# A change to a kernel

A Trainium2 kernel in raw Bass. Each change is traced through the code before it is run; then its result is given, and at the end why.

## The inputs

From the reference program:

~~~python
D_MODEL = 1024
BATCH = 1
SEQ = 512
DEPTH = 2
DEC_BATCH = 8
DEC_SEQ = 4
PAST_LEN = 256
PAGE_SIZE = 128
N_EVEN = (DEPTH + 1) // 2
N_ODD = DEPTH // 2
RET_HEADS = 4
RET_DK = 128
RET_DV = 128
RET_CHUNK = 128
RET_THETA = 10000.0
SG_GROUPS = 4
SG_CH = 128
SG_CHUNK = 128
RET_W = RET_HEADS * RET_DK
SG_W = SG_GROUPS * SG_CH
EVEN_IN = 4 * RET_W + 2 * SG_W
EVEN_OUT = RET_HEADS * RET_DV + SG_W
NSA_HEADS = 16
NSA_KV = 4
HEAD_DIM = D_MODEL // NSA_HEADS
NSA_REP = NSA_HEADS // NSA_KV
NSA_Q_W = NSA_HEADS * HEAD_DIM
NSA_KV_W = 6 * NSA_KV * HEAD_DIM
ODD_IN = NSA_Q_W + NSA_KV_W + 3 * NSA_HEADS
CMP_LEN = 32
CMP_STRIDE = 16
SEL_BLK = 64
SEL_TOPK = 16
SEL_QBLK = 64
WINDOW = 512
WIN_BLK = 128
ROPE_DIM = HEAD_DIM // 4
ROPE_THETA = 500000.0
ATTN_SCALE = HEAD_DIM ** -0.5
D_FF = ((8 * D_MODEL // 3 + 127) // 128) * 128
CONV_W = 3
EPS = 1e-6
NEG = -1e30
FORCE = 1e9
kernel_name = 'retnet_gmlp_nsa_convffn_hybrid_step'
~~~

The reference program's inputs, by name, type and shape:

~~~text
x_prompt: float32 [1, 512, 1024]
x_sample: float32 [8, 4, 1024]
state_ret: float32 [1, 8, 4, 128, 128]
cache_cmp: float32 [1, 20, 128, 2, 4, 64]
cache_sel: float32 [1, 20, 128, 2, 4, 64]
state_win: float32 [1, 8, 256, 2, 4, 64]
state_ffn: float32 [2, 8, 2, 5632]
page_table: int32 [8, 2]
norm_mix_pre: float32 [2, 1024]
norm_mix_post: float32 [2, 1024]
norm_ffn_pre: float32 [2, 1024]
norm_ffn_post: float32 [2, 1024]
e_w_in: float32 [1, 1024, 3072]
e_w_out: float32 [1, 1024, 1024]
e_sg_ln_g: float32 [1, 512]
e_sg_ln_b: float32 [1, 512]
e_sg_w: float32 [1, 4, 128, 128]
e_sg_b: float32 [1, 4, 128]
o_w_in: float32 [1, 1024, 2608]
o_w_out: float32 [1, 1024, 1024]
o_pe_k: float32 [1, 32, 64]
o_pe_v: float32 [1, 32, 64]
o_phi_k: float32 [1, 32, 64, 64]
o_phi_v: float32 [1, 32, 64, 64]
f_w_in: float32 [2, 1024, 5632]
f_conv_w: float32 [2, 3, 5632]
f_conv_b: float32 [2, 5632]
f_w_out: float32 [2, 2816, 1024]
~~~

## The kernel

This version passes the check below. Parts that the changes do not touch are left out, as marked.

~~~python
from contextlib import ExitStack
import numpy as np
import concourse.bass as bass
from concourse import mybir
F32 = mybir.dt.float32
F32R = mybir.dt.float32r
ALU = mybir.AluOpType
ACT = mybir.ActivationFunctionType
AX_X = mybir.AxisListType.X
P = 128
D = 1024
DC = D // P
SEQ, DB, DS = 512, 8, 4
NS = DB * DS
T = NS + SEQ
TH = T // 2
TQ = T // 4
NT = 1 + SEQ // P
# ... lines 19 to 34 left out
UNIT = 2048
# ... lines 36 to 119 left out
E_IN, E_OUT, F0 = 0, 12, 16
# ... lines 121 to 139 left out
def build_program(nc, a, o):
    with ExitStack() as ctx:
# ... lines 142 to 156 left out
        xT = sb("xT", [P, DC, T])
# ... lines 158 to 160 left out
        raw = sb("raw", [P, 2, UNIT])
        wH, wL = sb("wH", [P, 2, UNIT], F32R), sb("wL", [P, 2, UNIT], F32R)
# ... lines 163 to 167 left out
        gains = sb("gains", [P, DC, 8])
# ... lines 169 to 186 left out
        sqf = [conv[:, 0, 0:T], conv[:, 1, 0:T]]
        sqm_t = sb("sqm", [P, 2, T], at=R0 + DC * T * 4)
        sqm = [sqm_t[:, 0, :], sqm_t[:, 1, :]]
        place["at"] = R0
        qT, kT = sb("qT", [P, RH, T]), sb("kT", [P, RH, T])
        vN, svn = sb("vN", [P, NT, 512]), sb("svn", [P, NT, 512])
        silu_g, uT = sb("silu_g", [P, RH, T]), sb("uT", [P, RH, T])
# ... lines 194 to 199 left out
        cosE = sb("cosE", [P, T])
        sin_at = place["at"]
        sinE, swp = sb("sinE", [P, T]), sb("swp", [P, T])
# ... lines 203 to 213 left out
        xsE = sb("xsE", [P, DC, NS], at=st_at)
# ... lines 215 to 219 left out
        gin = sb("gin", [8, D])
        xn = sb("xn", [P, NT, D])
        xsum, xroot, xrec = sb("xsum", [P, NT]), sb("xroot", [P, NT]), sb("xrec", [P, NT])
        place["at"] = R0 + (DC + 2) * T * 4
# ... lines 224 to 238 left out
        gT = sb("gT", [48, T], at=O1)
# ... lines 240 to 247 left out
        qT0 = sb("qT0", [P, R, SEQ], at=HL_AT + 4 * T * 4)
# ... lines 249 to 257 left out
        spare = raw[:, O_OUT % 2, :].rearrange("p (e q c) -> p e q c", e=2, q=NPG)
# ... lines 259 to 266 left out
        yout = sb("yout", [P, NT, D], at=R0 + DC * T * 4 + 64)
        gemm = [ctx.enter_context(nc.psum_tensor(f"gemm{n}", [P, 2, 512], F32)) for n in range(2)]
        misc = ctx.enter_context(nc.psum_tensor("misc", [P, 4, 512], F32))
        b4, b5, b6, b7 = (misc[:, n, :] for n in range(4))
# ... lines 271 to 277 left out
        def token_bank(u, t):
            return gemm[(FIRST_CHUNK[u] + t - 1) % 2][:, (t - 1) // 2, :]
# ... lines 280 to 283 left out
        raw_ready = [sem("raw_ready0"), sem("raw_ready1")]
        hi_ready, lo_ready = sem("hi_ready"), sem("lo_ready")
# ... lines 286 to 288 left out
        h_hi, h_ready, ht_ready = sem("h_hi"), sem("h_ready"), sem("ht_ready")
        sq_ready, sq_used = sem("sq_ready"), sem("sq_used")
        root_ready, rec_ready, rstd_ready = sem("root_ready"), sem("rec_ready"), sem("rstd_ready")
        x_ready, y_scaled = sem("x_ready"), sem("y_scaled")
        pe_c, act_c, dve_c, pool_c = sem("pe_chain"), sem("act_chain"), sem("dve_chain"), sem("pool_chain")
        loads, x_in = sem("first_loads"), sem("x_in")
        ident_in = sem("ident_in")
        consts = sem("consts_set")
        x_pooled, POOLED_AFTER = consts, 3
        xt_turned, xt_ready, gain_ready = sem("xt_turned"), sem("xt_ready"), sem("gain_ready")
# ... lines 299 to 305 stand in the diff
        cmp_done, cmp_ev, vct_turned = sem("cmp_done"), sem("cmp_ev"), sem("vct_turned")
        e_in = sem("e_in")
        gate_turned, gate_ready, gates_s, gates_sev = sem("gate_turned"), sem("gate_ready"), sem("gates_s"), sem("gates_sev")
        ln_var, ln_root, svn_ready = sem("ln_var"), sem("ln_root"), sem("svn_ready")
        swapped, roped = sem("swapped"), sem("roped")
        k_turned, k_ready, in_done, in_ready, qd_ready = sem("k_turned"), sem("k_ready"), sem("in_done"), sem("in_ready"), sem("qd_ready")
        o_done, o_ev, st_done, st_ready = sem("o_done"), sem("o_ev"), sem("st_done"), sem("st_ready")
# ... lines 313 to 320 left out
        x_rooted, x_scaled, xs_hi = hroot, hrec, ln_root
# ... lines 322 to 347 left out
        tile_in = [x_in, phi_in, row_first[2], out_stored, page_sp[1]]
# ... lines 349 to 362 left out
        def sample_heads(z):
            j, g2 = z // 2, z % 2
            half = slice(64 * g2, 64 * g2 + 64)
            src = gemm[1][half, :, :].rearrange("p a (b j g r n) -> p (a b) j g r n", b=4, j=2, g=2, n=DS)
# ... lines 367 to 382 left out
        def unit_source(u):
            kind, layer, n, _ = UNITS[u]
            s = u % 2
            if kind == "odd_out":
                w = a["o_w_out"][0].rearrange("(j g r d) n -> j g d r n", j=2, g=2, r=R)
                for j in range(2):
                    for g2 in range(2):
                        yield (raw[64 * g2:64 * g2 + 64, s, 1024 * j:1024 * j + 1024].rearrange("p (r n) -> p r n", r=R),
                               w[j, g2, :, :, 256 * n:256 * n + 256])
            elif kind in ("even_tok", "odd_tok"):
                columns, part = n
                w = {"even_tok": a["e_w_in"], "odd_tok": a["o_w_in"]}[kind][0]
                yield (raw[:, s, :].rearrange("p (k n) -> p k n", k=DC // 2),
                       w[512 * part:512 * part + 512, columns:columns + 512].rearrange("(k p) n -> p k n", p=P))
            elif kind in ("even_in", "even_out"):
                w = {"even_in": a["e_w_in"], "even_out": a["e_w_out"]}[kind][0]
                yield raw[:, s, :].rearrange("p (k n) -> p k n", k=DC), w[:, 256 * n:256 * n + 256].rearrange("(k p) n -> p k n", p=P)
            elif kind == "odd_in":
                width = 48 if n == 10 else 256
                yield (raw[:, s, :].rearrange("p (k n) -> p k n", k=DC)[:, :, 0:width],
# ... lines 403 to 410 left out
        landed, total = [], [0, 0]
        for u in range(len(UNITS)):
            total[u % 2] += 16 * {"ffn_in": 2, "odd_out": 4}.get(UNITS[u][0], 1)
            landed.append(total[u % 2])
# ... lines 415 to 426 left out
        def _(sp):
            sp.dma_start(ident[:, :], a["ident"]).then_inc(ident_in, 16)
            sp.dma_start(xin[0:NS, 0, :], a["x_sample"].rearrange("b s d -> (b s) d")).then_inc(x_in, 16)
            for t in range(1, NT):
                sp.dma_start(xin[:, t, :], a["x_prompt"][0][P * (t - 1):P * t, :]).then_inc(tile_in[t], 16)
            def load_unit(u):
# ... lines 433 to 436 left out
                for dst, src in unit_source(u):
                    sp.dma_start(dst, src).then_inc(raw_ready[u % 2], 16)
            def load_ffn(layer):
                for half in range(2):
# ... lines 441 to 443 left out
                    def load_in(slot, i):
                        for ab in range(2):
                            sp.dma_start(raw[:, slot, :].rearrange("p (k n) -> p k n", k=DC)[:, :, P * ab:P * ab + P],
                                         w_in[:, :, i + (ab * 2 * FH + half * FH), :]).then_inc(raw_ready[slot], 16)
# ... lines 448 to 455 left out
                    with sp.Fori(0, DC // 2) as t:
                        for z in range(2):
                            slot = (u1 + z) % 2
                            sp.wait_ge(lo_ready, t * 2 + (u1 + z - 1))
                            sp.dma_start(raw[:, slot, 0:FH * P].rearrange("p (k n) -> p k n", k=FH),
                                         w_out[:, :, t * 2 + z, :]).then_inc(raw_ready[slot], 16)
# ... lines 462 to 472 left out
            for ab in range(2):
                sp.dma_start(raw[:, F0 % 2, :].rearrange("p (k n) -> p k n", k=DC)[:, :, P * ab:P * ab + P],
                             a["f_w_in"][0].rearrange("(k p) (c n) -> p k c n", p=P, n=P)[:, :, ab * 2 * FH, :]).then_inc(raw_ready[F0 % 2], 16)
# ... lines 476 to 480 left out
            for sem_ in qk_ev:
                sp.wait_ge(sem_, 6)
# ... lines 483 to 501 left out
        def _(pe):
            order = Order(pe, pe_c)
            def turn(out, in_, sem_=None, k=P, base=0):
                ins = pe.transpose(out, in_, ident[base:base + k, base:base + k])
                if sem_ is not None:
                    order(ins, sem_)
                return ins
# ... lines 509 to 515 left out
            def feature_chunk(u, j, nk, xh, xl, fill=None, ks=None, m=P, act_from=None, part_of=(0, None)):
# ... lines 517 to 520 left out
                for n_k, k in list(enumerate(ks or range(nk)))[part_of[0]:part_of[1]]:
# ... lines 522 to 526 left out
                    wh, wl = wH[:, u % 2, at:at + m], wL[:, u % 2, at:at + m]
                    for part, (w, x) in enumerate(((wh, xh), (wh, xl), (wl, xh))):
                        for n in range(2):
                            ins = pe.matmul(gemm[c % 2][0:m, n, 0:TH], w, x[:, k, n * TH:(n + 1) * TH],
# ... lines 531 to 533 left out
            def token_products(u, k, t):
                ts, at = tile_start(t), (k % 4) * 512
                wh, wl = wH[:, u % 2, at:at + 512], wL[:, u % 2, at:at + 512]
# ... lines 537 to 540 left out
            def sample_products(u, xs):
                part = token_part(u)
                if part == 0 and u != E_IN:
                    pe.wait_ge(sample_ev, SAMPLES_AFTER + parts_before(u) // 2)
                if parts_before(u) in (0, 1, 4, 5):
                    pe.wait_ge(xs_ready, XS_AFTER + (part + 2 if u >= O_IN else 1))
                for q in range(4):
                    ins = pe.matmul(b4[32 * q:32 * q + 32, :], xs[:, 4 * part + q, :], raw[:, u % 2, q * 512:(q + 1) * 512],
                                    start=(part == 0), stop=(part == 1))
                order(ins, sample_read)
            def token_unit(u, xs, fill=None):
# ... lines 552 to 559 left out
                if fill is not None:
                    for t in range(3, 5):
                        take_bank(c0 + t - 1, True)
                    for k in ks:
                        pe.wait_ge(h_ready, DC * fill + k + 1)
                        if u == E_IN:
                            if k < 3:
                                pe.wait_ge(x_scaled, NT + k + 1)
                            else:
# ... lines 569 to 577 stand in the diff
                    return
                for t in range(1, NT):
                    if part == 0 and t >= 3:
                        take_bank(c0 + t - 1, True)
                    for k in ks:
                        ins = token_products(u, k, t)
                    if part:
                        order(ins, gemm_done)
                    elif t == 2:
# ... lines 587 to 589 left out
            def first_pair(u, fill):
# ... lines 591 to 593 left out
                for k in range(DC):
                    pe.wait_ge(h_ready, DC * fill + k + 1)
                    for j in range(2):
                        at = k * 256 + j * P
                        wh, wl = wH[:, u % 2, at:at + P], wL[:, u % 2, at:at + P]
                        for part, (w, x) in enumerate(((wh, hH), (wh, hL), (wl, hH))):
                            for z in range(2):
                                ins = pe.matmul(gemm[(c + j) % 2][:, z, 0:TH], w, x[:, k, z * TH:(z + 1) * TH],
# ... lines 602 to 606 left out
            def square_sum(n, m, sq):
# ... lines 608 to 610 left out
                for q in range(4):
                    ins = pe.matmul(b4[32 * q:32 * q + 32, 0:TQ], mean_d[:, :], sq[m % 2][:, q * TQ:(q + 1) * TQ],
                                    start=(m == 0), stop=(m == DC - 1))
                order(ins, sq_used)
            def next_norm(n, sq):
                stay_busy(12)
                for m in range(DC):
                    square_sum(n, m, sq)
                    stay_busy(1 if m < DC - 1 else 6)
                spread_rstd(n)
                stay_busy(10)
# ... lines 622 to 625 left out
                                    start=True, stop=True)
                order(ins, rstd_ready)
            def stay_busy(count, bank=None):
                for _ in range(count):
                    pe.matmul((b7 if bank is None else bank)[:, 0:P], ident[:, :], ident[:, :], start=True, stop=True)
            pe.wait_ge(ident_in, 16)
            stay_busy(20)
# ... lines 633 to 663 stand in the diff
            def retention_scores(c):
                lo, hi = chunk_cols(c)
                pe.wait_ge(roped, 8)
                if c:
                    pe.wait_ge(s0_ready, c)
                for h in range(RH):
                    turn(b4[:, h * P:(h + 1) * P], kT[:, h, lo:hi], k_turned if h == RH - 1 else None)
# ... lines 671 to 673 left out
            def retention_values(c):
# ... lines 675 to 686 left out
                for h in range(RH):
                    ins = pe.matmul(b7[:, h * P:(h + 1) * P], kN[:, h, :], vN[:, c + 1, h * P:(h + 1) * P], start=True, stop=True)
                order(ins, st_done)
            def sample_scores():
                pe.wait_ge(roped, 8)
                for h in range(RH):
                    turn(b6[0:NS, h * P:(h + 1) * P], kT[:, h, 0:NS], kns_turned if h == RH - 1 else None)
                for h in range(RH):
                    ins = pe.matmul(b7[0:NS, h * NS:(h + 1) * NS], kT[:, h, 0:NS], qT[:, h, 0:NS], start=True, stop=True)
# ... lines 696 to 709 left out
            def sample_states(h):
                pe.wait_ge(vb_ready, h + 1)
                for bb, bank in enumerate((b4, b5)):
# ... lines 713 to 726 left out
            def gate_weights():
                pe.wait_ge(e_in, E_LOADS)
                for g in range(4):
                    turn(b7[:, g * P:(g + 1) * P], sgw[:, g, :], gate_turned if g == 3 else None)
                pe.wait_ge(gate_ready, 1)
                for g in range(4):
                    ins = pe.matmul(b5[0:NS, g * NS:(g + 1) * NS], row_of_s[:, :],
                                    wmT[0:4, g, 0:4].unsqueeze(1).to_broadcast([4, DB, 4]), start=True, stop=True)
                order(ins, gates_s)
            for n in range(12):
                u = E_IN + n
                if n:
                    unit(u)
                if n < 4:
                    token_unit(u, xsE, 0 if n == 0 else None)
                else:
                    for j in range(2):
# ... lines 744 to 750 left out
                        elif n >= 8:
                            retention_values(n - 8)
                            sample_states(n - 8)
                        elif n == 4 and j == 0:
# ... lines 755 to 759 left out
            for h in range(RH):
                pe.wait_ge(hsq, h + 1)
                for q in range(4):
                    ins = pe.matmul(gemm[last % 2][32 * q:32 * q + 32, 0, 0:TQ], mean_k[:, h, :], hsqs[h % 2][:, q * TQ:(q + 1) * TQ],
# ... lines 764 to 770 left out
            pe.wait_ge(hrec, X_SCALED + 1)
            for h in range(RH):
                if h >= 2:
                    pe.wait_ge(ret_ready, h - 1)
                for q in range(4):
                    ins = pe.matmul(misc[:, 2 * (h % 2) + q // 2, (q % 2) * TQ:(q % 2 + 1) * TQ],
                                    ident[:, 32 * q + h:32 * q + h + 1].to_broadcast([P, P]), kT[:, 1, 0:TQ], start=True, stop=True)
# ... lines 778 to 849 left out
            def ffn(layer, fill, n):
                first = F0 if layer == 0 else F1
                for half in range(2):
# ... lines 853 to 869 left out
                    with pe.Fori(0, FH // 2) as t:
                        for z in range(2):
# ... lines 872 to 879 left out
                            turn(b7[0:64, 0:P], tail[:, (e0 + i - 1) % 2, :]).then_inc(tail_turned, 1)
# ... lines 881 to 915 left out
            def turn_rows():
                pe.wait_ge(o_ropes, 1)
                pe.wait_ge(sample_ev, SAMPLES_AFTER + 4)
# ... lines 919 to 1023 left out
            for n in range(N_UNITS + LAG + 1):
# ... lines 1025 to 1028 left out
                if n < N_UNITS:
                    if n % 36 == 0:
                        for sem_ in qk_ev:
                            pe.wait_ge(sem_, 3 + 3 * (n // 36))
# ... lines 1033 to 1068 left out
            for z in range(4):
                turn(misc[:, 2, z * NS:(z + 1) * NS], kvN[0:NS, 0, (2 * (z // 2) + 2) * 256 + (z % 2) * P:(2 * (z // 2) + 2) * 256 + (z % 2 + 1) * P],
                     kn_turned if z == 3 else None, k=NS)
            for b in range(DB):
                for j in range(2):
                    ins = pe.matmul(gemm[0][64 * j:64 * j + 64, 0, b * NCS:(b + 1) * NCS], qS[:, b, j, :, :], kcs[:, b, j, :], start=True, stop=True)
# ... lines 1075 to 1081 left out
            for b in range(DB):
                turn(gemm[1][0:2 * NCS, b // 4, (b % 4) * P:(b % 4 + 1) * P], cpb[:, b, :, :].rearrange("p j m -> p (j m)"),
                     z_turned if b == DB - 1 else None)
            for b in range(DB):
# ... lines 1086 to 1089 left out
                for br in range(2):
# ... lines 1091 to 1094 left out
                    for kt in range(3):
                        w = P if kt < 2 else NS
                        turn(misc[0:w, 2 + br, kt * P:(kt + 1) * P], prs[:, b % 2, br, kt * P:kt * P + w], ps_turned if kt == 2 else None)
                if b + 1 < DB:
                    sample_scores(b + 1)
                else:
                    stay_busy(6, gemm[0][:, 0, :])
# ... lines 1102 to 1118 left out
            stay_busy(2, gemm[0][:, 0, :])
            turn_outputs(DB - 1)
            stay_busy(12, gemm[0][:, 0, :])
# ... lines 1122 to 1126 left out
            stay_busy(16, gemm[0][:, 0, :])
            for m in range(DC):
                chunk_added(pe, FINAL_POST, m)
                for half in range(2):
# ... lines 1131 to 1134 left out
                    for z, t in enumerate(tiles):
                        w = NS if t == 0 else P
                        turn(misc[0:w, 3 * (n % 2), z * P:(z + 1) * P],
                             xT[:, m, tile_start(t):tile_start(t) + w], out_turned if z == len(tiles) - 1 else None)
                if m < DC - 2:
                    stay_busy(2, gemm[0][:, 0, :])
        @block.scalar
        def _(act):
            order = Order(act, act_c)
            def activate(out, in_, func, sem_=None, **kw):
                order(act.activation(out, in_, func, **kw), sem_)
            def split_hi(u):
                if u >= LAST_UNIT:
                    return
                act.wait_ge(raw_ready[u % 2], landed[u])
                if u - 2 in TOKEN_UNITS and token_part(u - 2) == 0:
                    act.wait_ge(part_done, PARTS_AFTER + parts_before(u - 2) // 2 + 1)
                elif u >= 2:
                    act.wait_ge(gemm_done, FIRST_CHUNK[u - 1])
                activate(unit_view(wH, u), unit_view(raw, u), ACT.Copy, hi_ready)
# ... lines 1155 to 1158 left out
            def root(n):
# ... lines 1160 to 1162 left out
                activate(rq[:, :], b4[:, 0:TQ], ACT.Sqrt, root_ready, bias=eps[:, 0:1])
            def fill_hi(fill, k, src, first=0):
                if k == first and fill:
                    act.wait_ge(gemm_done, FIRST_CHUNK[FILL_AFTER[fill]])
                activate(hH[:, k, :], src, ACT.Copy, h_hi)
# ... lines 1168 to 1171 left out
            def chunk_ready(c):
                act.wait_ge(gemm_done, c + 1)
                return gemm[c % 2]
            def load_root():
                activate(root_probe[:, :], eps[:, 0:1], ACT.Sqrt)
            act.wait_ge(consts, 3)
            load_root()
            for t in range(NT):
                rows = NS if t == 0 else P
                act.wait_ge(tile_in[t], 16)
# ... lines 1182 to 1200 stand in the diff
            meet(act, order, 0)
            for n in range(12):
                u = E_IN + n
                split_hi(u + 1)
                if n in (0, 1, 2):
                    continue
                what = UNITS[u][2] if n > 3 else None
                for j in range(UNITS[u][3]):
                    c = FIRST_CHUNK[u] + j
                    if n > 3 and what < 4:
# ... lines 1211 to 1214 left out
                        activate(halves(swp[0:64, :]), ps[64:128, :, 0:TH], ACT.Copy)
                        activate(halves(swp[64:128, :]), ps[0:64, :, 0:TH], ACT.Copy, swapped)
                    elif n == 3:
                        chunk_ready(c)
                        activate(vN[:, j + 1, :], token_bank(u, j + 1), ACT.Copy, evacuated[c % 2])
# ... lines 1220 to 1222 left out
                    elif what in (6, 7):
                        activate(halves(silu_g[:, 2 * (what - 6) + j, :]), chunk_ready(c)[:, :, 0:TH], ACT.Silu, evacuated[c % 2])
            load_root()
            c = FIRST_CHUNK[E_IN + 9] + 1
# ... lines 1227 to 1237 left out
            activate(kT[:, 0, 0:TQ], gemm[(FIRST_CHUNK[E_OUT] - 1) % 2][:, 0, 0:TQ], ACT.Sqrt, hroot, bias=eps[:, 0:1])
# ... lines 1239 to 1242 left out
            def take_pages(first):
                if first == DB * NPG - 2:
                    act.wait_ge(pe_clear, 2)
                    act.wait_ge(pe_turned, 2)
                    for g2 in range(2):
                        activate(cT[:, :, :, g2, 2 * DB, 0:2], b7[:, 0:32].rearrange("p (z h s) -> p z s h", z=2, h=2), ACT.Copy, pe_ev if g2 else None)
                for n in (first, first + 1):
                    b, z = n // 2, n % 2
                    act.wait_ge(page_turned, n + 1)
                    for g2 in range(2):
                        activate(cT[:, z, :, g2, 0:2 * DB, :].rearrange("p s (j b) u -> p j s b u", j=2)[:, :, :, b, :],
                                 misc[:, 1 + n % 2, :].rearrange("p (j g u s) -> p g j s u", j=2, g=2, s=8)[:, g2], ACT.Copy, page_ev if g2 else None)
            def take_blocks(z):
                ps = gemm[1][:, 0, :] if z else b7
                act.wait_ge(cmp_done, z + 1)
                activate(pe_bias[:, z:z + 1], ps[:, 2 * DB * NCS:2 * DB * NCS + 1], ACT.Copy, bias_ev)
# ... lines 1259 to 1262 left out
            def take_rows(layer):
                for b in range(3):
                    act.wait_ge(rows_turned, 3 * layer + b + 1)
                    w = min(4, FH - 4 * b)
                    activate(rows_t[:, 4 * b:4 * b + w, :], misc[:, 3 - b, 0:w * P].rearrange("p (i r) -> p i r", i=w), ACT.Copy, rows_ev)
            def project_out(first, n):
                for i in range(4):
# ... lines 1270 to 1272 left out
                    for j in range(2):
# ... lines 1274 to 1277 left out
                        activate(halves(y[:, m, :]), chunk_ready(c)[:, :, 0:TH], ACT.Copy, evacuated[c % 2])
# ... lines 1279 to 1285 left out
            def next_squares(n, post, sq):
                for m in range(DC):
                    chunk_added(act, post, m)
                    square(n, m, xT[:, m, :], sq)
                root(n)
            def ffn(layer, n):
# ... lines 1292 to 1295 left out
                for half in range(2):
                    for i in range(FH):
                        u, e = first + half * (FH + DC) + i, (2 * layer + half) * FH + i
                        U = up[e % 2]
                        for j in range(2):
# ... lines 1301 to 1305 left out
                            activate(U[:, j, 0:6 * DB].rearrange("p (b r) -> p b r", b=DB)[:, :, 2:6],
                                     ps[:, 0, 0:NS].rearrange("p (b r) -> p b r", b=DB), ACT.Copy)
                            activate(U[:, j, 50:50 + TH - NS], ps[:, 0, NS:TH], ACT.Copy)
                            activate(U[:, j, 50 + TH - NS:UW], ps[:, 1, 0:TH], ACT.Copy, evacuated[c % 2])
# ... lines 1310 to 1417 left out
            def take_in(n):
                j, z = TURNS[n]
                act.wait_ge(qk_turned, n + 1)
                activate(qTs[j][:, z, :] if z < R else (ksT, kwT)[z - R][:, j, :], misc[:, 2 + n % 2 if n < 6 else 3, :], ACT.Copy, qk_ev[0])
# ... lines 1422 to 1436 left out
            def take_keys(b):
                for br in range(2):
# ... lines 1439 to 1442 left out
                    activate(kTs[:, b % 2, br, :, 0:PAST], misc[:, br, :].rearrange("p (j t) -> p j t", j=2), ACT.Copy, ks_ev)
# ... lines 1444 to 1451 left out
            for slot in range(2):
                activate(kTs[:, slot, :, :, PAST:KW], misc[:, 2, 0:4 * NS].rearrange("p (e j t) -> p e j t", e=2, j=2), ACT.Copy, kn_ev)
# ... lines 1454 to 1458 left out
            activate(cpTs[:, :, :], gemm[1][0:2 * NCS, :, :].rearrange("p a (b e) -> p (a b) e", b=4), ACT.Copy, z_ev)
            for b in range(DB):
# ... lines 1461 to 1465 left out
                activate(pTs[:, :, 0:2, :], misc[:, 2:4, 0:2 * P].rearrange("p e (k q) -> p e k q", k=2), ACT.Copy, ps_ev)
                activate(pTs[0:NS, :, 2, :], misc[0:NS, 2:4, 2 * P:3 * P], ACT.Copy, ps_ev)
# ... lines 1468 to 1470 left out
            for z in range(4):
                dst, src = sample_heads(z)
                activate(dst(hH), src, ACT.Copy, o_hi)
# ... lines 1474 to 1479 left out
            for n in range(2 * DC):
                m, half = n // 2, n % 2
                act.wait_ge(out_turned, n + 1)
                if half == 0:
                    activate(yout[0:NS, 0, m * P:(m + 1) * P], misc[0:NS, 0, 0:P], ACT.Copy)
                    activate(yout[:, 1, m * P:(m + 1) * P], misc[:, 0, P:2 * P], ACT.Copy, out_ev)
                else:
                    activate(yout[:, 2:5, m * P:(m + 1) * P], misc[:, 3, 0:3 * P].rearrange("p (t f) -> p t f", t=3), ACT.Copy, out_ev)
        @block.vector
        def _(dve):
            order = Order(dve, dve_c)
            def split_lo(u):
                if u >= LAST_UNIT:
                    return
                dve.wait_ge(hi_ready, u + 1)
                order(dve.tensor_tensor(unit_view(wL, u), unit_view(raw, u), unit_view(wH, u).bitcast(F32), ALU.subtract), lo_ready)
# ... lines 1496 to 1504 left out
            def norm_fill(n, fill, xs=None):
                rec(n)
                for k in range(DC + 1):
                    if k < DC:
                        order(dve.scalar_tensor_tensor(halves(y[:, k, :]), halves(xT[:, k, :]), gains[:, k, NORM_GAIN[n]:NORM_GAIN[n] + 1],
                                                       RS, ALU.mult, ALU.mult), ht_ready)
                    if k:
                        fill_lo(fill, k - 1, y[:, k - 1, :])
                    if xs is not None and k in (4, 8):
                        order(dve.tensor_copy(xs[:, k - 4:k, :], y[:, k - 4:k, 0:NS]), xs_ready)
            def residual(n):
                rec(n)
                for k in range(DC + 1):
                    if k < DC:
                        order(dve.scalar_tensor_tensor(halves(y[:, k, :]), halves(y[:, k, :]), gains[:, k, NORM_GAIN[n]:NORM_GAIN[n] + 1],
                                                       RS, ALU.mult, ALU.mult), y_scaled)
                    if k and k - 1 not in POOLED:
                        dve.wait_ge(y_scaled, DC * (n // 2) + k)
                        order(dve.tensor_tensor(xT[:, k - 1, :], xT[:, k - 1, :], y[:, k - 1, :], ALU.add), x_ready)
                order.wait()
                dve.wait_ge(x_pooled, POOLED_AFTER + len(POOLED) * (n // 2 + 1))
            def scale_tile(t):
                rows = NS if t == 0 else P
                dve.wait_ge(x_rooted, t + 1)
                order(dve.reciprocal(xrec[0:rows, t:t + 1], xroot[0:rows, t:t + 1]))
                order.wait()
# ... lines 1531 to 1561 stand in the diff
            def gate_weights():
                dve.wait_ge(gate_turned, 1)
                order(dve.tensor_tensor(wmT[:, :, :], by4(b7), tril[:, :].unsqueeze(1).to_broadcast([P, 4, P]), ALU.mult), gate_ready)
                dve.wait_ge(gates_s, 1)
                order(dve.tensor_tensor(wmS[:, :, :], b5[0:NS, 0:4 * NS].rearrange("p (g i) -> p g i", g=4),
                                        same_s[:, :].unsqueeze(1).to_broadcast([NS, 4, NS]), ALU.mult), gates_sev)
            def layer_norm():
                dve.wait_ge(e_in, E_LOADS)
                allx = svn[:, :, :].rearrange("p t (g c) -> p (t g) c", g=4)
                def per_group(row):
                    return lns[:, row, :].unsqueeze(2).to_broadcast([P, 4 * NT, P])
# ... lines 1573 to 1575 left out
                order(dve.tensor_scalar(lns[:, 0, :], lns[:, 3, :], -1.0 / P, None, ALU.mult))
                order.wait()
                order(dve.tensor_tensor(allx, allx, per_group(0), ALU.add))
                split_lo(E_IN + 3)
                for t in range(NT):
                    order.wait()
                    order(dve.tensor_tensor(lnt[:, :], svn[:, t, :], svn[:, t, :], ALU.mult))
# ... lines 1583 to 1585 left out
            def layer_norm_scaled():
                allx = svn[:, :, :].rearrange("p t (g c) -> p (t g) c", g=4)
                def per_group(row):
                    return lns[:, row, :].unsqueeze(2).to_broadcast([P, 4 * NT, P])
# ... lines 1590 to 1592 left out
                order(dve.tensor_tensor(allx, allx, per_group(3), ALU.mult))
                for op, vec in ((ALU.mult, lng), (ALU.add, lnb)):
                    order.wait()
                    order(dve.tensor_tensor(svn[:, :, :], svn[:, :, :], vec[:, :].unsqueeze(1).to_broadcast([P, NT, 512]), op),
                          svn_ready if vec is lnb else None)
            def rope(c, what, j):
# ... lines 1599 to 1602 left out
                order(dve.scalar_tensor_tensor(halves(dst[:, h, :]), gemm[c % 2][:, :, 0:TH], scale, halves(cosE[:, :]),
                                               ALU.mult, ALU.mult), evacuated[c % 2])
                order(dve.scalar_tensor_tensor(swp[:, :], swp[:, :], scale, sinE[:, :], ALU.mult, ALU.mult))
                order.wait()
                order(dve.tensor_tensor(dst[:, h, :], dst[:, h, :], swp[:, :], ALU.add), roped)
            def retention_scores(c):
# ... lines 1609 to 1612 left out
                order(dve.tensor_tensor(kN[:, :, :], by4(b4), kdec[:, 0:4].unsqueeze(2).to_broadcast([P, 4, P]), ALU.mult), k_ready)
                order(dve.tensor_tensor(qd[:, :, :], qT[:, :, lo:hi], qdec[:, :, :], ALU.mult), qd_ready)
                dve.wait_ge(in_done, c + 1)
                order(dve.tensor_tensor(inner[:, :, :], by4(b5), decay[:, :, :], ALU.mult), in_ready)
            def retention_values(c):
# ... lines 1618 to 1621 left out
                if c == 0:
                    order(dve.tensor_copy(st[:, :, :], by4(b7)), st_ready)
                else:
                    for h in range(RH):
                        order(dve.scalar_tensor_tensor(st[:, h, :], st[:, h, :], float(GAMMA[h] ** P), b7[:, h * P:(h + 1) * P],
                                                       ALU.mult, ALU.add), st_ready if h == RH - 1 else None)
            def sample_scores():
                dve.wait_ge(kns_turned, 1)
                order(dve.tensor_tensor(kNs[:, :, :], by4(b6[0:NS, :]), kdec[0:NS, 4:8].unsqueeze(2).to_broadcast([NS, 4, P]), ALU.mult), ks_ready)
                order(dve.tensor_tensor(qds[:, :, :], qT[:, :, 0:NS], qdecs[:, :, :], ALU.mult), qds_ready)
                dve.wait_ge(ins_done, 1)
                order(dve.tensor_tensor(inner_s[:, :, :], b7[0:NS, 0:4 * NS].rearrange("p (h i) -> p h i", h=4), decs[:, :, :], ALU.mult), ins_ready)
            def sample_outputs(h):
# ... lines 1635 to 1638 left out
                order(dve.tensor_tensor(vB[:, :, :], vN[0:NS, 0, h * P:(h + 1) * P].unsqueeze(1).to_broadcast([NS, DB, P]),
                                        batch_of[:, :].unsqueeze(2).to_broadcast([NS, DB, P]), ALU.mult), vb_ready)
            def sample_states(h):
                dve.wait_ge(s0_done, h + 1)
                for bb, bank in enumerate((b4, b5)):
                    part = s0[:, 4 * bb:4 * bb + 4, h % 2, :]
                    order(dve.scalar_tensor_tensor(part, part, float(GAMMA[h] ** DS), by4(bank), ALU.mult, ALU.add),
                          s0_ready if bb else None)
            def mix_tokens():
                for c in range(NT):
# ... lines 1649 to 1653 left out
                    else:
                        for g in range(4):
                            order(dve.tensor_tensor(uT[:, g, 0:NS].rearrange("p (b i) -> p b i", b=DB), ps[:, g, :].rearrange("p (b i) -> p b i", b=DB),
                                                    sgb[:, g, 0:DS].unsqueeze(1).to_broadcast([P, DB, DS]), ALU.add), mix_ready if g == 3 else None)
            def sample_rows(u, dst, view=lambda ps: ps):
                ps = [view(b4[32 * q:32 * q + 32, :]) for q in range(4)]
                dve.wait_ge(sample_read, READS_AFTER + parts_before(u) + 1)
                order(dve.tensor_copy(dst, ps[0]))
                for q in range(1, 4):
                    order.wait()
                    order(dve.tensor_tensor(dst, dst, ps[q], ALU.add), sample_ev if q == 3 else None)
            for n in range(12):
                u = E_IN + n
                if n == 1:
                    sample_rows(u, svn[0:NS, 0, :])
                elif n == 3:
# ... lines 1670 to 1709 left out
            for h in range(RH):
                if h == 2:
                    for k in (6, 7):
                        fill_lo(1, k, uT[:, k - 4, :], 4)
                    dve.wait_ge(hroot, X_ROOTED + 1)
# ... lines 1715 to 1947 left out
        def _(pool):
# ... lines 1949 to 1954 left out
            for dst, src in ((spread[:, :, :], a["spread"].rearrange("p (q m) -> p q m", q=4)),
                             (gin[0:2, :], a["norm_mix_pre"]), (gin[2:4, :], a["norm_mix_post"]),
                             (gin[4:6, :], a["norm_ffn_pre"]), (gin[6:8, :], a["norm_ffn_post"])):
                pool.dma_start(dst, src).then_inc(loads, 16)
            order(pool.memset(pool_mark[:, :], 0.0), phase)
            pool.wait_ge(raw_ready[0], landed[0])
# ... lines 1961 to 2055 left out
            def store_rows(br, sem_):
# ... lines 2057 to 2062 left out
                pool.dma_start(dst, kvN[:, 1:NT, 512 * br:512 * br + 512]).then_inc(sem_, 16)
# ... lines 2064 to 2091 left out
            for n in range(N_UNITS):
                j, qt, w, r, br = attention_unit(n)
                if w == 0:
                    part = pr[:, n % 4, :, 0:R * NCP].rearrange("p g (r m) -> p g r m", r=R)
                    pool.wait_ge(c_factor, n // 9 + 1)
                    order(pool.tensor_tensor(part, part, crs[:, 2, :, :].unsqueeze(3).to_broadcast([P, 2, R, NCP]), ALU.mult), scaled)
                else:
                    pool.wait_ge(recip_ready, 8 * (n // 9) + w)
                    keys = (qt + 1) * P
                    for g2 in range(2):
                        at = (br + 1) * 16 + (2 * j + g2) * R + r
                        part = pr[:, n % 4, g2, 0:keys]
                        order(pool.tensor_scalar(part, part, rscale[:, n % 4, g2:g2 + 1], gN[:, qt + 1, at:at + 1], ALU.mult, ALU.mult), scaled)
# ... lines 2105 to 2113 left out
                if b in (0, 2, 4):
                    if b:
                        pool.wait_ge(os_done, (1, 4)[b // 2 - 1])
                    load_rows(pool, b + 3, row_in[b // 2])
            meet(pool, order, 5)
            ffn(1)
            residual(3)
# ... lines 2121 to 2127 stand in the diff
ODD_LOADS = 16 * 4
BIN_LOADS = 16 * 3
ROWS_OUT = 16 * (1 + 2 + 2 + DB)
GS_LOADS = 16 * (G * R + 2)
LAST_UNIT = len(UNITS)
FINAL_POST = 3
N_FFN_HALVES = 4
# ... lines 2135 to 2157 left out
~~~

## The check

Each version is built for the chip and then run in the instruction-level simulator with its race detector on. The run must end, and the outputs must be finite and agree with the reference within bounds. A version can fail by a data race, a semaphore race, a deadlock, NaN or inf, wrong values, a read of memory that it has not written, or a refusal by the build. The simulator fills memory that was never written with NaN and refuses most reads of bytes that still belong to an earlier tile.

## Change 1, to the kernel above

~~~diff
--- before.py
+++ after.py
@@ -299,7 +299,7 @@
         part_done, PARTS_AFTER = ident_in, 16
         sample_read, READS_AFTER = xt_turned, 7 + DC
         xs_ready, XS_AFTER = gain_ready, 1
-        sample_ev, SAMPLES_AFTER = xt_ready, NT - 1
+        sample_ev, SAMPLES_AFTER = xt_ready, 2
         phi_in, page_in = sem("phi_in"), [sem(f"page_in{n}") for n in range(2)]
         page_turned, page_ev, pe_in_land = sem("page_turned"), sem("page_ev"), sem("pe_in_land")
         pe_clear, paired, pe_turned, pe_ev, bias_ev = sem("pe_clear"), sem("paired"), sem("pe_turned"), sem("pe_ev"), sem("bias_ev")
@@ -569,9 +569,8 @@
                                 unit(u)
                         for t in range(1, NT):
                             ins = token_products(u, k, t)
-                        if u == E_IN and k < 2:
-                            for dc in ((3, 4, 5), (6, 7))[k]:
-                                turn_normal(dc)
+                        if u == E_IN:
+                            turn_normal(k + 2)
                         if k == 2:
                             sample_products(u, xs)
                     order(ins, part_done)
@@ -633,31 +632,40 @@
             pe.wait_ge(x_in, 16)
             for dc in range(DC):
                 turn(b6[:, dc * NS:(dc + 1) * NS], xin[0:NS, 0, dc * P:(dc + 1) * P], xt_turned if dc == DC - 1 else None, k=NS)
-            for t in range(1, NT):
-                pe.wait_ge(tile_in[t], 16)
-                if t >= 3:
-                    pe.wait_ge(xt_ready, t - 1)
+            def turn_tokens(t):
                 for dc in range(DC):
                     turn(gemm[t % 2][:, dc // 4, (dc % 4) * P:(dc % 4 + 1) * P], xin[:, t, dc * P:(dc + 1) * P], xt_turned if dc == DC - 1 else None)
-                if t == 2:
-                    pe.wait_ge(loads, LOADS)
-                    for dc in range(DC):
-                        turn(b7[:, dc * 8:(dc + 1) * 8], gin[:, dc * P:(dc + 1) * P], xt_turned if dc == DC - 1 else None, k=8)
-                stay_busy(6, b4)
+            for t in range(1, 3):
+                pe.wait_ge(tile_in[t], 16)
+                turn_tokens(t)
+                stay_busy(6 if t == 1 else 2, b4)
+            pe.wait_ge(loads, LOADS)
+            for dc in range(DC):
+                turn(b7[:, dc * 8:(dc + 1) * 8], gin[:, dc * P:(dc + 1) * P], xt_turned if dc == DC - 1 else None, k=8)
+            stay_busy(2, b4)
+            pe.wait_ge(tile_in[3], 16)
+            pe.wait_ge(x_rooted, NT + 1)
+            turn_tokens(3)
+            stay_busy(4, b4)
             def turn_normal(dc):
-                if dc < 3:
+                if dc == 1:
+                    pe.wait_ge(xt_ready, 1)
+                elif dc == 2:
                     pe.wait_ge(gain_ready, 1)
-                    pe.wait_ge(xt_ready, 1)
-                else:
+                elif dc >= 3:
                     pe.wait_ge(h_ready, dc - 2)
                 for t in range(1, NT):
                     turn(misc[:, 1 + dc % 3, (t - 1) * P:t * P], xn[:, t, dc * P:(dc + 1) * P], xt_turned if t == NT - 1 else None)
-            pe.wait_ge(x_scaled, 1)
+            pe.wait_ge(x_scaled, NT)
+            turn_normal(0)
+            pe.wait_ge(tile_in[4], 16)
+            pe.wait_ge(x_rooted, NT + 3)
+            turn_tokens(4)
             for dc in range(DC):
                 turn(b4[:, dc * NS:(dc + 1) * NS], xn[0:NS, 0, dc * P:(dc + 1) * P], xt_turned if dc == DC - 1 else None, k=NS)
-            pe.wait_ge(x_scaled, NT)
-            for dc in range(3):
-                turn_normal(dc)
+            turn_normal(1)
+            pe.wait_ge(xt_ready, 2)
+            pe.wait_ge(x_rooted, NT + 4)
             meet(pe, order, 0)
             def chunk_cols(c):
                 return (NS + P * c, NS + P * (c + 1))
@@ -1182,19 +1190,25 @@
                 activate(xn[0:rows, t, :], xin[0:rows, t, :], ACT.Square, accum_out=xsum[0:rows, t:t + 1])
                 order.wait()
                 activate(xroot[0:rows, t:t + 1], xsum[0:rows, t:t + 1], ACT.Sqrt, x_rooted, bias=eps[0:rows, 0:1], scale=1.0 / D)
-            act.wait_ge(xt_turned, 6)
-            for n in range(2):
-                activate(xT[:, 4 * n:4 * n + 4, NS + 3 * P:T], gemm[0][:, n, :].rearrange("p (c t) -> p c t", c=4), ACT.Copy)
+            def take_tokens(t, after):
+                act.wait_ge(xt_turned, after)
+                for n in range(2):
+                    activate(xT[:, 4 * n:4 * n + 4, NS + (t - 1) * P:NS + t * P], gemm[t % 2][:, n, :].rearrange("p (c t) -> p c t", c=4), ACT.Copy,
+                             x_rooted if n else None)
+            def weight_quarter(k, sem_):
+                activate(wH[:, 0, 512 * k:512 * k + 512], raw[:, 0, 512 * k:512 * k + 512], ACT.Copy, sem_)
+            take_tokens(1, 2)
+            act.wait_ge(raw_ready[0], landed[0])
+            weight_quarter(0, x_rooted)
+            take_tokens(2, 3)
             act.wait_ge(gain_ready, 1)
             for k in range(DC):
-                act.wait_ge(xt_turned, 8 + k)
+                act.wait_ge(xt_turned, 8 + k if k else 6)
                 activate(hH[:, k, NS:T], misc[:, 1 + k % 3, :], ACT.Copy, h_hi, scale=gains[:, k, 0:1])
-                if k < 3:
-                    if k == 0:
-                        act.wait_ge(raw_ready[0], landed[0])
-                    activate(wH[:, 0, 512 * k:512 * k + 512], raw[:, 0, 512 * k:512 * k + 512], ACT.Copy, x_rooted)
-                elif k == 3:
-                    activate(wH[:, 0, 1536:2048], raw[:, 0, 1536:2048], ACT.Copy, hi_ready)
+                if k == 0:
+                    take_tokens(4, 7)
+                elif k < 4:
+                    weight_quarter(k, x_rooted if k < 3 else hi_ready)
                 if k == 2:
                     act.wait_ge(xs_ready, XS_AFTER + 1)
                     activate(hH[:, :, 0:NS], xsE[:, :, :], ACT.Copy, xs_hi)
@@ -1531,31 +1545,31 @@
                 order(dve.tensor_scalar(xn[0:rows, t, :], xin[0:rows, t, :], xrec[0:rows, t:t + 1], None, ALU.mult), x_scaled)
             dve.wait_ge(xt_turned, 1)
             order(dve.tensor_copy(xT[:, :, 0:NS], b6[:, 0:DC * NS].rearrange("p (c t) -> p c t", c=DC)), xt_ready)
-            scale_tile(0)
-            for t in range(1, NT - 1):
-                dve.wait_ge(xt_turned, t + 1 + (t > 2))
-                for n in range(2):
-                    order(dve.tensor_copy(xT[:, 4 * n:4 * n + 4, NS + (t - 1) * P:NS + t * P], gemm[t % 2][:, n, :].rearrange("p (c t) -> p c t", c=4)),
-                          xt_ready if n else None)
-                if t == 2:
+            for t in range(NT):
+                if t == 3:
                     dve.wait_ge(xt_turned, 4)
                     order(dve.tensor_copy(gains[:, :, :], b7[:, 0:DC * 8].rearrange("p (c t) -> p c t", c=DC)), gain_ready)
                 scale_tile(t)
-            scale_tile(NT - 1)
-            dve.wait_ge(xt_turned, 7)
-            order(dve.tensor_tensor(xsE[:, :, :], b4[:, 0:DC * NS].rearrange("p (c t) -> p c t", c=DC),
-                                    gains[:, :, 0:1].to_broadcast([P, DC, NS]), ALU.mult), xs_ready)
             for k in range(DC):
                 if k < 3:
-                    dve.wait_ge(x_rooted, NT + k + 1)
+                    dve.wait_ge(x_rooted, NT + (2, 5, 6)[k])
                     order(dve.tensor_tensor(wL[:, 0, 512 * k:512 * k + 512], raw[:, 0, 512 * k:512 * k + 512],
                                             wH[:, 0, 512 * k:512 * k + 512].bitcast(F32), ALU.subtract), x_scaled)
+                    if k == 0:
+                        dve.wait_ge(xt_turned, 5)
+                        for n in range(2):
+                            order(dve.tensor_copy(xT[:, 4 * n:4 * n + 4, NS + 2 * P:NS + 3 * P], gemm[1][:, n, :].rearrange("p (c t) -> p c t", c=4)),
+                                  xt_ready if n else None)
                 elif k == 3:
                     dve.wait_ge(hi_ready, 1)
                     order(dve.tensor_tensor(wL[:, 0, 1536:2048], raw[:, 0, 1536:2048], wH[:, 0, 1536:2048].bitcast(F32), ALU.subtract), lo_ready)
                 dve.wait_ge(h_hi, k + 1)
                 order(dve.scalar_tensor_tensor(hL[:, k, NS:T], misc[:, 1 + k % 3, :], gains[:, k, 0:1], hH[:, k, NS:T].bitcast(F32),
                                                ALU.mult, ALU.subtract), h_ready)
+                if k == 0:
+                    dve.wait_ge(xt_turned, 8)
+                    order(dve.tensor_tensor(xsE[:, :, :], b4[:, 0:DC * NS].rearrange("p (c t) -> p c t", c=DC),
+                                            gains[:, :, 0:1].to_broadcast([P, DC, NS]), ALU.mult), xs_ready)
             dve.wait_ge(xs_hi, 1)
             order(dve.tensor_tensor(hL[:, :, 0:NS], xsE[:, :, :], hH[:, :, 0:NS].bitcast(F32), ALU.subtract))
             meet(dve, order, 0)
@@ -2121,7 +2135,7 @@
             pool.wait_ge(rows_stored, 64 * N_FFN_HALVES)
 LOADS = 16 * 5
 PHI_LOADS = 16 * 4
-X_ROOTED, X_SCALED = NT + 3, NT + 3
+X_ROOTED, X_SCALED = NT + 6, NT + 3
 E_LOADS = 16 * 15
 ROWS_LAND = 16 * 12
 N_POOL = (DB * NPG * 5 + 3) // 4
~~~

### Trace

1. Hunks in order.
- `SAMPLES_AFTER` goes from NT-1 = 4 to 2 (`sample_ev` is `xt_ready`).
- In `token_unit`, the turns of chunks 3..7 during k = 0, 1 become `turn_normal(k + 2)` on every k of E_IN. This touches `misc[1..3]` (b5, b6, b7) and `xt_turned`.
- The PE prologue now turns tiles 1 and 2, gains, tile 3, chunk 0, tile 4, sample xn and chunk 1. New waits on `x_rooted` and `xt_ready` appear.
- ACT gets `take_tokens` for tiles 1, 2 and 4, and `weight_quarter`; its waits on `xt_turned` and increments of `x_rooted` change.
- `X_ROOTED` becomes NT+6.

2. `xt_turned` up to the meet. Sample xin gives 1 (b6), tile 1 gives 2 (gemm[1]), tile 2 gives 3 (gemm[0]), gains give 4 (b7), tile 3 gives 5 (gemm[1]), chunk 0 gives 6 (b5), tile 4 gives 7 (gemm[0]), sample xn gives 8 (b4), chunk 1 gives 9 (b6). The waits are `take_tokens(1, 2)`, `take_tokens(2, 3)`, 6 for k = 0, `take_tokens(4, 7)` and 9 for k = 1 on ACT, and 1, 4, 5, 8 on DVE. All match.

3. `x_rooted`: roots 1..5, tile 1 gives 6, quarter 0 gives 7, tile 2 gives 8, tile 4 gives 9, quarter 1 gives 10, quarter 2 gives 11.
- PE turns tile 3 into gemm[1] behind NT+1 = 6 and tile 4 into gemm[0] behind NT+3 = 8. Both old contents are then read out.
- Before the meet PE waits NT+4 = 9 (gemm[0] free) and `xt_ready` 2 (gemm[1] free).
- DVE waits NT+2 = 7, NT+5 = 10, NT+6 = 11 for the quarters. `X_ROOTED` = NT+6 closes the count.

4. `x_scaled`: five tiles, then quarters at 6, 7, 8; `token_unit` waits `NT + k + 1`, and `X_SCALED` = NT+3 still holds. `xt_ready` gets 1 from the sample copy and 2 from tile 3, so `SAMPLES_AFTER` = 2 is right.

5. Can the prologue deadlock? `scale_tile(3)` sits behind `xt_turned` 4, which PE gives before its `x_scaled` NT wait. Tile 4 waits for ACT's tile 2, which sits behind `xt_turned` 3 and the first weight load. Chunk 1 needs only `xt_ready` 1. DVE k = 0 waits `x_rooted` 7, `xt_turned` 5, `h_hi` 1 and `xt_turned` 8, none of which needs DVE's own later work. No cycle there.

6. Banks. Chunk 0 enters b5, which earlier held nothing that another engine reads. Chunk 1 enters b6 behind `xt_ready` 1; chunk 2 enters b7 behind `gain_ready` 1. b4 is read by DVE for `xsE`, and `sample_products` writes b4 only behind `xs_ready` `XS_AFTER + 1` = 2. These close. Tile 4 of `xin` is now read after ACT may have begun hH chunk 0; whether those buffers overlap is on left-out lines, so nothing rests on it.

7. The turns inside E_IN. An even_tok unit holds 512 rows by 512 columns: `(k % 4) * 512`, UNIT = 2048. Its part 0 therefore has four k, and the branch "k < 3, else `unit(u)`" agrees. The new line gives chunks 2, 3, 4, 5 for k = 0..3. Which instruction turns 6 and 7? The old tuple `(6, 7)` was their only source, since the passing code already used all eight turns; no printed added line replaces it. For n = 1 the call has fill None and takes the other branch, which has no turn. Eight values of k would instead ask for chunks 8 and 9, past D = 1024. So chunks 6 and 7 are missing.

8. Does ACT then simply stop at `8 + k` = 14 for k = 6? `sample_read` is `xt_turned`, with `READS_AFTER = 7 + DC` = 15, and `sample_products` ends with `order(ins, sample_read)` at k = 2. Formerly all 15 turns preceded it. Now the counts are:
- k = 0: chunk 2 gives 10.
- k = 1: chunk 3 gives 11.
- k = 2: chunk 4 gives 12, then `sample_products` gives 13.
- k = 3: chunk 5 gives 14.

The answer of step 7 needs this correction: the shared count runs one ahead of the turns from 13 on.

9. ACT at k = 5 waits `xt_turned` 13, which the sample matmuls supply. It then reads `misc[:, 1 + 5 % 3, :]` = b7. Chunk 5 is turned into b7 only in PE's k = 3 trip, after `unit(u)`, the `h_ready` 4 wait and the token products of four tiles. Does anything order the two? `turn_normal(5)` waits `h_ready` 3, the end of chunk 2's reads; that says nothing about ACT's new k = 5 read. ACT has no wait for the turn at 14 until k = 6. DVE's k = 5 read follows `h_hi` 6 and has the same gap. So PE's write of b7 and ACT's and DVE's reads of b7 are unordered. The Trainium skill's page "PSUM — Partial Sum Buffer" says two different engines must be kept apart per bank and quadrant; nothing does so here.

10. Is this schedule-dependent? The missing order is fixed in the code. In time, PE runs a run of token matmuls between the sample increment and the turn, so ACT may well read chunk 2's old values. Either way the pair is unordered.

11. Later effects. At k = 6 ACT passes on 14 (chunk 5) and reads b5, which still holds chunk 3. At k = 7 it needs 15, which only the second part's `sample_products` can supply. If hidden lines make that part wait for `h_ready` 8 first, the kernel hangs; otherwise it goes on with wrong chunks. DVE's `READS_AFTER` waits are two increments short as well. All of this follows the access to b7 in step 9.

12. Weighing. The prologue reordering closes on its counts. The faults are the two missing turns and the sample increment that stands in for a turn. The earliest meeting point is the unordered b7 access by PE's chunk 5 turn and the k = 5 reads, still inside E_IN; the possible hang or stale values come later. The forecast is a data race, with a deadlock as the main alternative.

Verdict before the run: it fails with a data race (chance of passing: 4 in 100).

### Result

The version failed with a data race.

~~~text
PsumBankConflict: PSUM bank conflict (core 0): Activation READ(misc) and the earlier PE WRITE(misc) both use PSUM bank 7, partitions 0-31, and nothing orders them: the earlier instruction is PE instruction #166 and engine Activation is only synchronized with PE instructions through #150.
Prior Instruction I-1100 :  PE Matmult out=[dt.float32@misc_set+1920:[[2048, 128], [1, 128]]] in=[dt.float32@ident_sb_55_set:[[128, 128], [1, 128]], dt.float32@xn_119_set+4736:[[5120, 128], [1, 128]]] start_tensor_calc=True stop_tensor_calc=True is_transpose=True tile_size=(128, 128) tile_position=(0, 0)  update:S[xt_turned]++1
Current Instruction I-8793 : ACT Activation wait:S[xt_turned]>=13 out=[dt.float32r@hH_50_set+2752:[[4352, 128], [1, 512]]] in=[dt.float32@misc_set+1536:[[2048, 128], [1, 512]], 0, dt.float32@gains_62_set+40:[[64, 128], [1, 1]], 0] func=ActivationFunctionType.Copy  update:S[h_hi]++1
~~~

## Trying a fix

Step 9, with steps 7 and 8, found it: `xt_turned>=13` is met by the sample matmuls, while PE #166 is chunk 5's last turn into bank 7 and Activation is ordered only through #150. All of chunks 2 to 7 must be turned before `sample_products`.

~~~diff
--- before.py
+++ after.py
@@ -571,5 +571,6 @@
                             ins = token_products(u, k, t)
                         if u == E_IN:
-                            turn_normal(k + 2)
+                            for dc in range(2 * k + 2, min(2 * k + 4, DC)):
+                                turn_normal(dc)
                         if k == 2:
                             sample_products(u, xs)
~~~

Two turns in each of k = 0, 1, 2 bring `xt_turned` to 11, 13 and 15; the sample matmuls then give 16, as `READS_AFTER` expects. Turns 6 and 7 wait for `h_ready` 4 and 5, whose chunks 3 and 4 are turned by k = 1, so no cycle appears. The remaining risk is a fault after chunk 5 that the stopped run never reached, perhaps on a left-out line; passing is still the likelier outcome. Chance of passing: 87 in 100.

The patched version passed the check.

The run confirms that six turns in k = 0 to 2 close the fault on the check; the patched version was not run on a chip. It cures: chunk 5's turn now gives the count 13 that ACT waits for, and chunks 6 and 7 are turned again, at 14 and 15. It gives up one turn per trip: k < 3 carries two, k = 3 none. "must be turned before `sample_products`" holds for the present counts; shifting ACT's later waits for the chunks turned after it could also serve.

## Why change 1 failed

A wait for an absolute count orders an engine after its producer only if the count cannot be reached before that producer's increment. The original kernel shared the semaphore too, but issued every chunk turn before the sample matmuls, which protected these lines. By the Trainium skill's PSUM page, two engines on one bank and quadrant need an order. A chip would meet the fault too (not run): a collision or stale data is possible, and two chunks are missing in any case.

The trace in hindsight. The trace's forecast was right, and step 9 decided it on the counts of step 8. Step 11 falls short in one branch: "otherwise it goes on with wrong chunks" does not hold for long. If `parts_before(E_IN + 1)` is 1, as its printed uses suggest, DVE's `sample_rows` waits for 17 while the second part's `sample_products` reaches only 15. PE's next part 0 waits for the `sample_ev` that DVE gives only afterwards, so a hang is likely there too.

The failing run stopped before k = 6 and 7, so it leaves open which of step 11's outcomes would come first; that rests on left-out lines. The second fault, the missing turns of chunks 6 and 7, is absent from the patched version. Step 6 left the overlap of `xin` with hH to left-out lines; the patched version keeps that order and ran clean in the simulator.

To carry over. When a change moves producer instructions, for instance over loop trips, and their semaphore also counts another event, list every increment in issue order and check that no absolute wait can be met before its own producer has counted, and that every index is still produced.
